# A change to a kernel

A Trainium2 kernel in raw Bass. Each change is traced through the code before it is run; then its result is given, and at the end why.

## The inputs

From the reference program:

~~~python
D_MODEL = 1024
BATCH = 1
SEQ = 256
DEPTH = 2
MEM_TOKENS = 256
HEAD_DIM = 64
MIX_WIDTH = D_MODEL
MEM_HEADS = 4
MEM_WIDTH = MEM_HEADS * HEAD_DIM
MAIN_WIDTH = MIX_WIDTH - MEM_WIDTH
S5_GROUP_DIM = 16
S5_GROUPS = MAIN_WIDTH // S5_GROUP_DIM
S5_STATE = 64
S5_DT_MIN = 0.001
S5_DT_MAX = 0.1
MOBA_HEADS = MAIN_WIDTH // HEAD_DIM
MOBA_KV_HEADS = 4
MOBA_GROUP = MOBA_HEADS // MOBA_KV_HEADS
KV_WIDTH = MOBA_KV_HEADS * HEAD_DIM
MOBA_BLOCK = 256
MOBA_TOP_BLOCKS = 3
MOBA_Q_CHUNK = 16
D_FF_DENSE = 256 * ((8 * D_MODEL // 3 + 255) // 256)
N_EXPERTS = 8
TOP_K = 2
D_FF_EXPERT = 7 * D_MODEL // 2
N_A_LAYERS = DEPTH // 2
RMS_EPS = 1e-6
NEG_INF = -1e30
kernel_name = "yoco_s5_moba_mem_moe_trunk"
~~~

The reference program's inputs, by name, type and shape:

~~~text
x: float32 [1, 256, 1024]
mem: float32 [1, 256, 1024]
l0_mix_norm: float32 [1024]
l0_w_in: float32 [1024, 1024]
l0_s5_lam_re: float32 [48, 64]
l0_s5_lam_im: float32 [48, 64]
l0_s5_log_dt: float32 [48]
l0_s5_b_re: float32 [48, 64, 16]
l0_s5_b_im: float32 [48, 64, 16]
l0_s5_c_re: float32 [48, 16, 64]
l0_s5_c_im: float32 [48, 16, 64]
l0_s5_d: float32 [768]
l0_s5_w_glu: float32 [768, 768]
l0_s5_b_glu: float32 [768]
l0_mem_norm: float32 [1024]
l0_w_mem_k: float32 [1024, 256]
l0_w_mem_v: float32 [1024, 256]
l0_mem_q_gain: float32 [64]
l0_mem_k_gain: float32 [64]
l0_w_out: float32 [1024, 1024]
l0_ffn_norm: float32 [1024]
l0_ffn_w_gate: float32 [1024, 2816]
l0_ffn_w_up: float32 [1024, 2816]
l0_ffn_w_down: float32 [2816, 1024]
kv_norm: float32 [1024]
kv_w_k: float32 [1024, 256]
kv_w_v: float32 [1024, 256]
kv_k_gain: float32 [64]
l1_mix_norm: float32 [1024]
l1_w_in: float32 [1024, 1024]
l1_moba_q_gain: float32 [64]
l1_mem_norm: float32 [1024]
l1_w_mem_k: float32 [1024, 256]
l1_w_mem_v: float32 [1024, 256]
l1_mem_q_gain: float32 [64]
l1_mem_k_gain: float32 [64]
l1_w_out: float32 [1024, 1024]
l1_ffn_norm: float32 [1024]
l1_moe_router: float32 [1024, 8]
l1_moe_w_gate: float32 [8, 1024, 3584]
l1_moe_w_up: float32 [8, 1024, 3584]
l1_moe_w_down: float32 [8, 3584, 1024]
~~~

## The kernel

This version passes the check below. Parts that the changes do not touch are left out, as marked.

~~~python
import math
import numpy as np
import concourse.bass as bass
from concourse import mybir
from contextlib import ExitStack
P = 128
T = 256
TM = T // P
D = 1024
KT = D // P
HD = 64
GROUPS, GDIM, NSTATE = 48, 16, 64
MAIN = GROUPS * GDIM
PAIRS = GROUPS // 2
STEPS = 8
CHUNKS = T // STEPS
# ... lines 17 to 31 left out
def trunk(nc, w, out):
# ... lines 33 to 35 left out
    with ctx:
        ctx.enter_context(nc.allow_non_contiguous_dma(reason="short head gain vectors"))
        sems = {}
        def S(name):
            if name not in sems:
                sems[name] = ctx.enter_context(nc.semaphore(name))
            return sems[name]
# ... lines 43 to 46 left out
        def at(off, *shape, rows=P, row0=0):
            n = int(np.prod(shape))
            assert off >= RING_END or off + n <= RING_END
            v = ring[row0:row0 + rows, off:off + n] if off < RING_END else work[row0:row0 + rows, off - RING_END:off - RING_END + n]
            if len(shape) == 2:
                v = v.rearrange("p (a b) -> p a b", a=shape[0])
            if len(shape) == 3:
                v = v.rearrange("p (a b c) -> p a b c", a=shape[0], b=shape[1])
            return v
# ... lines 56 to 72 left out
        take_c = cut(C0, 53200)
        kT0 = take_c(4, T, rows=HD)
        kT1 = take_c(2, T)
        take_c(2 * T)
        vM = [take_c(TM, 256), take_c(TM, 256)]
        ident = take_c(P)
        iota = take_c(CAP)
        gT = take_c(G_ROWS)
        hg = take_c(5)
        hgk = take_c(1)
        gp = take_c(3)
        mh = take_c(32)
        ss = take_c(4)
        rs = take_c(4)
        hss = take_c(64)
        hrs = take_c(64)
# ... lines 89 to 95 stand in the diff
        GWC, GC = take_c(TM, 1), take_c(1)
        Tm = at(18432, 2, STEPS * PAIRS * GDIM)
        Tj = Tm.rearrange("p g (k j o) -> p g j k o", k=STEPS, j=PAIRS)
        Bm = at(18432, 2, PAIRS, P)
        KX = 24576
        W0bd = at(KX, 2, PAIRS, 32)
        prod = at(KX + 1536, 2, 4, 2 * P)
        MD = at(KX + 3584, PAIRS, GDIM, rows=32)
# ... lines 104 to 115 stand in the diff
        misc = cut(8192, 12288)
        braw = misc(2, PAIRS, GDIM)
        cT = misc(2, PAIRS, GDIM)
        cnat = misc(2, 3, P)
        Dbc = misc(PAIRS, GDIM, rows=32)
        mask16 = misc(GDIM, rows=32)
# ... lines 122 to 133 left out
        MKR = [at(8192 + 3000, TM, 256), at(C0 + 4 * T, TM, 256)]
        sqk = at(KX + 1536, 512)
        PB0, PT0, QT0 = at(HS0, 4, 2 * T), at(A0, 4, 2 * T), at(KX, 4, T, rows=HD)
# ... lines 137 to 252 left out
        def unit(pe, key, b, turn=None):
            n = uses[b]
            uses[b] += 1
            units[key] = (b, n)
            if turn is not None:
                pe.wait_ge(bank_free[b], turn.value(n, PER[b]))
            elif n:
                pe.wait_ge(bank_free[b], n)
            return PS[b]
        def ready(ins, key):
            ins.then_inc(bank_full[units[key][0]], 1)
        def got(eng, key, turn=None):
            b, n = units[key]
            eng.wait_ge(bank_full[b], n + 1 if turn is None else turn.value(n + 1, PER[b]))
            return PS[b]
        def free(ins, key):
            ins.then_inc(bank_free[units[key][0]], 1)
        def read_out(eng, key, turn=None):
            b, n = units[key]
            eng.wait_ge(bank_free[b], n + 1 if turn is None else turn.value(n + 1, PER[b]))
# ... lines 273 to 280 left out
        def part_free(eng, n, turn, key):
# ... lines 282 to 284 left out
            else:
                eng.wait_ge(S("part_used"), turn.count("part_used", sum(r not in ends_bank for r in range(n + 1))))
# ... lines 287 to 295 left out
        def f_free(eng, n):
            if n in f_bank:
                got(eng, f_bank[n])
            else:
                eng.wait_ge(S("f_used"), sum(r not in f_bank for r in range(n + 1)))
        item_done = {}
        def consumed(eng, n):
            if NAMES[n] in f_last:
                f_free(eng, f_last[NAMES[n]])
            else:
                b, use = item_done[NAMES[n]]
                eng.wait_ge(bank_full[b], use + 1)
# ... lines 308 to 314 left out
        def weights_there(eng, name):
            i = NAMES.index(name)
            eng.wait_ge(full[slot_of(i)], need[i])
# ... lines 318 to 322 left out
        def _(pe):
            mm = nc.tensor.matmul
# ... lines 325 to 355 left out
            def idle_products(b, n):
                pe.wait_ge(bank_free[b], uses[b])
                for _ in range(n):
                    mm(PS[b][:, 0:P], lhsT=ident, rhs=ident, start=True, stop=True)
# ... lines 360 to 399 left out
            for q in range(4):
# ... lines 401 to 404 left out
                ready(last, ("memT", q))
            proj_half("win0b", HT, "win0", 1, (0, 1, 2, 3), None, {0: (6, cm, "cm"), 5: (7, pw, "pw")})
            pe.wait_ge(S("ld_c"), 64)
            for ri in range(2):
                p = unit(pe, ("cT", ri), 4 + ri)
                for a in range(3):
                    last = transpose(p[:, a * P:(a + 1) * P], cnat[:, ri, a])
                ready(last, ("cT", ri))
            def proj_kv(name, src, tag, banks, ahead=None):
                s = item(name)
                for m in range(TM):
                    p = unit(pe, (tag, m), banks[m])
                    for h in range(2):
                        for k in range(KT):
                            if ahead and m == 0 and h == 0:
                                ahead(k)
                            last = mm(p[:, h * 256:(h + 1) * 256], lhsT=src[:, k, m * P:(m + 1) * P],
                                      rhs=s[:, h * 2048 + k * 256:h * 2048 + (k + 1) * 256],
                                      start=(k == 0 and h == 0), stop=(k == KT - 1), skip_group_check=True)
                    ready(last, (tag, m))
# ... lines 425 to 428 left out
            pe.wait_ge(S("u5_act"), STEPS // 2)
            pe.wait_ge(S("u5_dve"), STEPS // 2)
            for n in range(12):
                if n % 4 == 0:
                    p = unit(pe, ("Ug", n // 4), n // 4)
                    for a in range(16):
                        g = n * 4 + a
                        last = nc.tensor.transpose(p[:, a * CHUNKS:(a + 1) * CHUNKS], U5[:, g], ident[CHUNKS:2 * CHUNKS, CHUNKS:2 * CHUNKS])
                    ready(last, ("Ug", n // 4))
                if n == 0:
                    pe.wait_ge(S("s5_w"), 12)
                ri, jq = n // 6, n % 6
                p = unit(pe, ("Bm", n), 4 + n % 2)
                for a in range(4):
                    last = transpose(p[:, a * P:(a + 1) * P], Wt[:, ri, jq * 4 + a])
                ready(last, ("Bm", n))
            for n in range(3):
                read_out(pe, ("Ug", n))
            vb = [unit(pe, ("V", n), n) for n in range(3)]
            for j in range(PAIRS):
                if j % 4 == 0:
                    for ri in range(2):
                        read_out(pe, ("Bm", 6 * ri + j // 4))
                for ri in range(2):
                    b, c0 = (vb[ri], j * CHUNKS) if j < 16 else (vb[2], (ri * 8 + j - 16) * CHUNKS)
                    for g2 in range(2):
                        last = mm(b[g2 * 64:(g2 + 1) * 64, c0:c0 + CHUNKS], lhsT=Bm[:, ri, j, g2 * 64:(g2 + 1) * 64],
                                  rhs=Ug[:, g2 * PAIRS + j], start=True, stop=True, skip_group_check=True)
                        if j == 15 and g2 == 1:
                            ready(last, ("V", ri))
            ready(last, ("V", 2))
            pe.wait_ge(S("s5_w0"), 4)
# ... lines 461 to 477 stand in the diff
                    p = unit(pe, ("mkT", l, m), banks[m])
                    if l:
                        for h in range(2):
                            last = transpose(p[:, h * P:(h + 1) * P], mkrow(l, m)[:, h * P:(h + 1) * P])
                    else:
# ... lines 483 to 489 stand in the diff
                    last = transpose(p[0:HD, h * P:(h + 1) * P], HS[:, m, MAIN + h * HD:MAIN + (h + 1) * HD])
                ready(last, ("q0T", m))
            def attention(tag, heads, masked, pbuf, pt_sb, banks):
                LB, PB = banks
                ng = len(heads) // 2
                def logits(n):
                    ps = [unit(pe, (tag, "L", n, a), LB[2 * (n % 2) + a]) for a in range(2)]
                    for m in range(TM):
                        for a in range(2):
                            if masked(2 * n + a):
                                o = m * T + m * P
                                mm(ps[a][:, o:o + P], lhsT=IDB[:, :], rhs=MSKB[:, :], start=(m == 0), stop=False,
                                   skip_group_check=True)
                    for m in range(TM):
                        for a in range(2):
                            _, q, k, _, _ = heads[2 * n + a]
                            nk = P * (m + 1) if masked(2 * n + a) else T
                            last = mm(ps[a][:, m * T:m * T + nk], lhsT=q[:, m * P:(m + 1) * P], rhs=k[:, 0:nk],
                                      start=(m == 0 and not masked(2 * n + a)), stop=True, skip_group_check=True)
                            if m == TM - 1:
                                ready(last, (tag, "L", n, a))
                def flip(n):
                    for a in range(2):
                        pe.wait_ge(S(tag + "_p"), 2 * n + a + 1)
                        p = unit(pe, (tag, "PT", n, a), PB[(2 * n + a) % len(PB)])
# ... lines 515 to 521 left out
                        ready(last, (tag, "PT", n, a))
                def outs(n):
                    for a in range(2):
                        read_out(pe, (tag, "PT", n, a))
                    p = unit(pe, (tag, "O", n), PB[2 * n % len(PB)])
                    for kt_ in range(TM):
                        for a in range(2):
                            m0 = P if kt_ and masked(2 * n + a) else 0
                            last = mm(p[64 * a:64 * a + 64, m0:T], lhsT=heads[2 * n + a][3][:, kt_],
                                      rhs=pt_sb[:, (n % 2) * 2 + a, kt_ * T:(kt_ + 1) * T - m0],
                                      start=(kt_ == 0), stop=(kt_ == TM - 1), skip_group_check=True)
                    ready(last, (tag, "O", n))
                return logits, flip, outs, ng
# ... lines 535 to 561 stand in the diff
            sb_ = item("glub")
            for n in range(6):
                s, n0, wn = (sa, n * P, 512) if n < 4 else (sb_, (n - 4) * P, 256)
                p = unit(pe, ("glu", n), 4 + n % 4)
                for k in range(6):
                    last = mm(p[:, 0:T], lhsT=s[:, k * wn + n0:k * wn + n0 + P], rhs=GT6[:, k], start=(k == 0), stop=(k == 5))
                ready(last, ("glu", n))
# ... lines 569 to 587 left out
            def flip_cols(tag, q, b, parts):
                p = unit(pe, ("T" + tag, q), b)
# ... lines 590 to 593 left out
                ready(last, ("T" + tag, q))
            wide("wout0a", "wout0", 0, (0, 1), (0, 1), (CTH0, CTL0), "wout0", state_space_and_memory)
            mem_keys(1, (6, 7))
# ... lines 597 to 601 left out
            for n, (kind, c, j) in enumerate(fparts):
                nf = FCH[c] // P
                if kind == "g" and j == 0:
                    hp = [unit(pe, ("h", c, f), f) for f in range(nf)]
                if kind == "d" and j == 0:
                    pe.wait_ge(S("hid_lo"), c + 1)
                    if c == 0:
                        acc = [unit(pe, ("ffn", b), 4 + b) for b in range(4)]
# ... lines 610 to 612 left out
                if n == 4:
                    pe.wait_ge(S("ones_f"), 1)
                    pe.wait_ge(S("dg"), 1)
                    p = unit(pe, "rsb", 6)
# ... lines 617 to 630 left out
                else:
                    h, kpp = "gu".index(kind), PART // FCH[c]
                    for kk_ in range(kpp):
# ... lines 634 to 636 left out
                        for f in range(nf):
                            o = kk_ * FCH[c] + f * P
                            last = three(hp[f][:, h * T:(h + 1) * T], [w_[:, o:o + P] for w_ in hl],
                                         [HTHL[:, x, k] for x in range(2)], h == 0 and k == 0, k == KT - 1,
                                         skip_group_check=True)
# ... lines 642 to 721 left out
            def gather(turn, key):
                for b in range(2):
                    p = unit(pe, (key, "xg", b), 7 - b, turn)
                    for kk_ in range(4):
                        k = 4 * b + kk_
                        for m in range(TM):
                            last = mm(p[:, kk_ * CAP:(kk_ + 1) * CAP], lhsT=HS[:, m, k * P:(k + 1) * P],
                                      rhs=PICK[:, m], start=(kk_ == 0 and m == 0), stop=(m == TM - 1),
                                      skip_group_check=True)
# ... lines 731 to 740 left out
            def expert(turn, key):
# ... lines 742 to 751 left out
                for n in range(NPT):
# ... lines 753 to 755 left out
                    if kind == "d":
# ... lines 757 to 761 left out
                        for f in (2 * j, 2 * j + 1):
                            for b in range(2):
                                o = f % 2 * D + b * 512
                                last = three(acc[b][0:CAP, :], (AT[c % 2][:, 0, f], AT[c % 2][:, 1, f]),
                                             [w_[:, o:o + 512] for w_ in hl],
                                             c == 0 and f == 0, c == NC_E - 1 and f == 3)
                                if c == NC_E - 1 and f == 3:
                                    ready(last, (key, "y", b))
                    else:
                        if j == 0:
                            p = unit(pe, (key, "gu", c, "gu".index(kind)), 2 * (c % 2) + "gu".index(kind), turn)
                        hl = part(n)
                        for a in range(4):
                            k = 4 * j + a
                            last = three(p[0:CAP, :], (XG[:, 0, k], XG[:, 1, k]),
                                         [w_[:, a * 512:(a + 1) * 512] for w_ in hl], k == 0, k == KT - 1)
# ... lines 778 to 780 left out
                        if j == 1:
                            ready(last, (key, "gu", c, "gu".index(kind)))
# ... lines 783 to 788 left out
                    if n == GT_AT:
                        pe.wait_ge(S("pgate"), turn.count("pgate", 1))
                        p2 = unit(pe, (key, "gt"), 7, turn)
                        for m in range(TM):
                            transpose(p2[0:CAP, m * P:(m + 1) * P], PICK[:, m])
                        for m in range(TM):
                            last = mm(p2[0:CAP, T:T + 1], lhsT=PICK[:, m], rhs=GWC[:, m], start=(m == 0), stop=(m == TM - 1),
                                      skip_group_check=True)
                        ready(last, (key, "gt"))
# ... lines 798 to 800 left out
            idle_products(7, 7)
# ... lines 802 to 804 left out
            idle_products(5, 4)
# ... lines 806 to 813 left out
                for n, m in SC_AT.values():
                    scatter(Turn(end, first), (key, "end"), None, n, m)
            pe.wait_ge(S("flag"), 1)
            over = pe.value_load(flag[0:1, 0:1], min_val=0, max_val=1)
            passes("main", 0, NE)
# ... lines 819 to 824 stand in the diff
                consumed(sp, n)
            def e_used(turn, q, key):
                part_free(sp, 2 * q + 1, turn, key)
            def load_static(n):
                for dst, src in stream[n][1]:
                    sp.dma_start(dst(at(slot_of(n) * SLOT, SLOT)), src).then_inc(full[slot_of(n)], 16)
            for m in range(TM):
                sp.dma_start(XS[:, m], w["x"][0, m * P:(m + 1) * P, :]).then_inc(S(f"ld_x{m}"), 16)
            def load(dst, src, sem):
                sp.dma_start(dst, src).then_inc(S(sem), 16)
            for n in range(NA):
# ... lines 836 to 848 stand in the diff
                    if n >= 6:
                        got(sp, ("m0", "L", 1, 1) if s == NSLOT - 1 else ("yT", 2))
                load_static(n)
                if n == 0:
                    for ri, name in enumerate(("l0_s5_b_re", "l0_s5_b_im")):
                        for g2 in range(2):
                            load(braw[g2 * 64:(g2 + 1) * 64, ri], w[name][g2 * PAIRS:(g2 + 1) * PAIRS].rearrange("j p i -> p j i"), "ld_b")
                if n == 1:
                    for m in range(TM):
                        sp.dma_start(MEMR[:, m], w["mem"][0, m * P:(m + 1) * P, :]).then_inc(S(f"ld_mem{m}"), 16)
                    for ri, name in enumerate(("l0_s5_c_re", "l0_s5_c_im")):
                        for g2 in range(2):
                            load(cnat[:, ri, :, g2 * 64:(g2 + 1) * 64],
                                 w[name][g2 * PAIRS:(g2 + 1) * PAIRS].rearrange("(a jj) o p -> (jj o) a p", a=3), "ld_c")
                    for g2 in range(2):
                        load(Dbc[g2 * GDIM:(g2 + 1) * GDIM], w["l0_s5_d"][g2 * PAIRS * GDIM:(g2 + 1) * PAIRS * GDIM]
                             .rearrange("(a j o) -> a j o", a=1, o=GDIM).to_broadcast([GDIM, PAIRS, GDIM]), "ld_d")
                    for n, name in enumerate(("l0_mem_q_gain", "l0_mem_k_gain", "l1_mem_q_gain", "l1_mem_k_gain", "l1_moba_q_gain")):
                        for g2 in range(2):
                            load(hg[g2 * HD:(g2 + 1) * HD, n:n + 1], w[name].rearrange("(p a) -> p a", a=1), "ld_hg")
                    for g2 in range(2):
                        load(hgk[g2 * HD:(g2 + 1) * HD], w["kv_k_gain"].rearrange("(p a) -> p a", a=1), "ld_hg")
                    load(ROUT, w["l1_moe_router"].rearrange("(k p) e -> p k e", p=P), "ld_router")
                if NAMES[n] == "memkv1":
                    for h in range(2):
                        for m in range(TM):
                            read_out(sp, ("win0", h, m))
                    for s in range(STEPS):
                        for m in range(TM):
                            sp.dma_start(U4[m * 16:(m + 1) * 16, s], HS[s:P:STEPS, m, 0:MAIN]).then_inc(S(f"u_step{s}"), 16)
            def load_expert(e, q):
                kind, c = items[q]
                slot = at(e_slot(q) * SLOT, SLOT)
                if kind == "d":
                    src = w["l1_moe_w_down"][bass.ds(e, 1), c * 512:(c + 1) * 512, :].rearrange("e (k p) n -> p (e k) n", p=P)
                    sp.dma_start(slot.rearrange("p (k n) -> p k n", n=D), src).then_inc(full[e_slot(q)], 16)
                else:
                    src = w["l1_moe_w_gate" if kind == "g" else "l1_moe_w_up"][bass.ds(e, 1), :, c * 512:(c + 1) * 512] \
                        .rearrange("e (k p) n -> p (e k) n", p=P)
                    sp.dma_start(slot.rearrange("p (k n) -> p k n", n=512), src).then_inc(full[e_slot(q)], 16)
# ... lines 889 to 900 left out
            def passes(key, first, end):
                with sp.Fori(first, end - 1) as i:
# ... lines 903 to 906 left out
            sp.wait_ge(S("flag"), 1)
            over = sp.value_load(flag[0:1, 0:1], min_val=0, max_val=1)
            passes("main", 0, NE)
            for n, m in SC_AT.values():
                read_out(sp, (("main", "end"), "sc", n, m))
                sp.dma_start(out[0, m * P:(m + 1) * P, n * 512:(n + 1) * 512],
                             XS[:, m, n * 512:(n + 1) * 512]).then_inc(S("stored"), 16)
            with sp.If(over > 0):
                first_items(Turn(NE - 1, 0), NE - 1, EARLY, NSLOT, "main")
                passes("over", NE, PASSES * NE)
                sp.wait_ge(S("x_final"), 1)
                sp.dma_start(out[0].rearrange("(m p) n -> p m n", p=P), XS).then_inc(S("stored_over"), 16)
                sp.wait_ge(S("stored_over"), 16)
            sp.wait_ge(S("stored"), 64)
        @block.gpsimd
        def _(pool):
            g = nc.gpsimd
            n_chain = [0]
            def link(ins):
                n_chain[0] += 1
                ins.then_inc(S("pool_chain"), 1)
                pool.wait_ge(S("pool_chain"), n_chain[0])
# ... lines 929 to 934 left out
            def root(tag, n, src, dst, width):
                pool.wait_ge(S("ss_" + tag), n)
                link(g.tensor_scalar(src, src, 1.0 / width, EPS, ALU.mult, ALU.add))
                g.tensor_tensor(dst, src, mh[:, 0:src.shape[-1]], ALU.pow).then_inc(S("rs_" + tag), 1)
# ... lines 939 to 941 left out
            link(g.tensor_tensor(mask16, ident[0:32, 0:GDIM], ident[0:32, GDIM:32], ALU.add))
            g.tensor_tensor(MD, Dbc, mask16.unsqueeze(1).to_broadcast([32, PAIRS, GDIM]), ALU.mult).then_inc(S("skip"), 1)
            link(g.memset(W0bd, 0.0))
            def complex_sums(dst, tag, n0, ops):
                for n in range(PAIRS // 2):
                    pool.wait_ge(S("prods"), 4 * (n0 + n + 1))
                    b = (n0 + n) % 2
                    for ri in range(2):
                        last = g.tensor_tensor(dst[:, ri, 2 * n:2 * n + 2], prod[:, b, 2 * ri].rearrange("p (j c) -> p j c", j=2),
# ... lines 951 to 953 left out
            complex_sums(Wt, "w", 0, (ALU.subtract, ALU.add))
            pool.wait_ge(S("s5_w"), 12)
            for ri in range(2):
                for g2 in range(2):
                    g.tensor_copy(W0bd[g2 * 64:(g2 + 1) * 64, ri, :, g2 * GDIM:(g2 + 1) * GDIM],
# ... lines 959 to 973 stand in the diff
                link(g.tensor_copy(CTH0[:, n], CT[:, n]))
                g.tensor_tensor(CTL0[:, n], CT[:, n], CTH0[:, n].bitcast(fp), ALU.subtract).then_inc(S("ct0_lo"), 1)
            def o_halves(tag, n, dst, k, low):
                read_out(pool, (tag, "O", n))
                link(g.tensor_copy(dst[:, k], CT[:, k]))
                g.tensor_tensor(low[:, k], CT[:, k], dst[:, k].bitcast(fp), ALU.subtract).then_inc(S(tag + "_ct"), 1)
# ... lines 980 to 995 left out
            def out_weights(name, c0, n):
                hi_, lo_, x = weight_part(name, c0, n)
# ... lines 998 to 1002 left out
            root("kvh", 1, hss[:, 0:8], hrs[:, 0:8], HD)
            for c in range(2, 4):
                out_weights("wout1a", c * PART, PART).then_inc(S("wout1_lo"), 1)
            root("q1a", 2, hss[:, 8:24], hrs[:, 8:24], HD)
            root("q1b", 2, hss[:, 24:40], hrs[:, 24:40], HD)
# ... lines 1008 to 1011 left out
        def _(act):
            ac = nc.scalar.activation
            def load(dst, src, sem):
                act.dma_start(dst, src).then_inc(S(sem), 16)
# ... lines 1016 to 1022 left out
            def square(src, tag, col, ld=None):
                for m in range(TM):
                    if ld:
                        act.wait_ge(S(f"{ld}{m}"), 16)
                    ac((at(12288, TM, D) if src is MEMR else HS)[:, m], src[:, m], ACT.Square,
                       accum_out=ss[:, col + m:col + m + 1]).then_inc(S("ss_" + tag), 1)
            def scale_rows(src, tag, col, done):
                act.wait_ge(S("rs_" + tag), 1)
                for m in range(TM):
                    ac(HS[:, m], src[:, m], ACT.Copy, scale=rs[:, col + m:col + m + 1]).then_inc(S(done), 1)
# ... lines 1033 to 1042 left out
            free(ac(gT, p[:, 0:G_ROWS], ACT.Copy), "gT")
            read_out(act, "gT")
            def gains_out(key, q, outs):
                p = got(act, (key, q))
                for dst, row in outs:
                    for a in range(2):
                        k = 2 * q + a
                        last = ac(dst[:, k], p[:, a * T:(a + 1) * T], ACT.Copy, scale=gT[:, row + k:row + k + 1])
# ... lines 1051 to 1054 left out
            def kv_out(tag, col, rows, vals):
                for m in range(TM):
                    p = got(act, (tag, m))
                    ac(rows(m), p[:, 0:256], ACT.Copy, scale=rs[:, col + m:col + m + 1])
                    free(ac(vals(m), p[:, 256:512], ACT.Copy, scale=rs[:, col + m:col + m + 1]), (tag, m))
            act.wait_ge(S("rs_mem"), 1)
            act.wait_ge(S("rs_x0"), 1)
            def win0_out(h):
                for m in range(TM):
                    p = got(act, ("win0", h, m))
                    free(ac(HS[:, m, h * 512:(h + 1) * 512], p[:, :], ACT.Copy, scale=rs[:, 2 + m:3 + m]), ("win0", h, m))
# ... lines 1066 to 1069 left out
            for ri in range(2):
                p = got(act, ("cT", ri))
                free(ac(cT[:, ri], p[:, 0:PAIRS * GDIM], ACT.Copy, scale=1.0 if ri == 0 else -1.0), ("cT", ri))
            for s in range(0, STEPS, 2):
                act.wait_ge(S(f"u_step{s}"), 32)
                ac(U5[:, :, s * GDIM:(s + 1) * GDIM], U4[:, s].rearrange("p (g i) -> p g i", i=GDIM), ACT.Copy).then_inc(S("u5_act"), 1)
            kv_out("mkv0", 0, lambda m: mkrow(0, m), lambda m: vM[0][:, m])
            for n in range(12):
                if n % 4 == 0:
                    p = got(act, ("Ug", n // 4))
                    free(ac(Ug[:, n * 4:n * 4 + 16], p[:, :].rearrange("p (a c) -> p a c", a=16), ACT.Copy), ("Ug", n // 4))
                p = got(act, ("Bm", n))
                ri, jq = n // 6, n % 6
                free(ac(Bm[:, ri, jq * 4:jq * 4 + 4], p[:, :].rearrange("p (a c) -> p a c", a=4), ACT.Copy), ("Bm", n))
            for n in range(3):
                p = got(act, ("V", n))
# ... lines 1086 to 1095 stand in the diff
                for m in range(TM):
                    p = got(act, ("mkT", l, m))
                    if l:
                        cp = ac(kT1[:, :, m * P:(m + 1) * P], p[:, 0:2 * P].rearrange("p (h t) -> p h t", h=2), ACT.Copy,
                                scale=gp[:, 1:2])
                    else:
# ... lines 1102 to 1111 stand in the diff
                ac(Xbd[g2 * 64:(g2 + 1) * 64, 1, :, g2 * 32 + 1:g2 * 32 + 32], VX[g2 * 64:(g2 + 1) * 64, 1, :, 0:31],
                   ACT.Copy).then_inc(S("xbd"), 1)
            def weights_hi(name, stage, c):
                if c == 0:
                    weights_there(act, name)
                hi_, _, x = weight_part(name, c * PART, PART)
                ac(hi_, x, ACT.Copy).then_inc(S(stage + "_hi"), 1)
# ... lines 1119 to 1129 left out
                return PS[units[(tag, "L", n, a)][0]]
            def pt_out(tag, n, pt, masked):
                for a in range(2):
                    p = got(act, (tag, "PT", n, a))
                    d = pt[:, (n % 2) * 2 + a]
# ... lines 1135 to 1150 stand in the diff
                        softmax("m0", i, PB0, lambda h: False, M0_HEADS)
                if n >= 2:
                    act.wait_ge(S("ct0"), n - 1)
                p = got(act, ("glu", n))
                free(ac(SIG[:, n % 2], p[:, 0:T], ACT.Sigmoid, bias=gT[:, G_BGLU + n:G_BGLU + n + 1]), ("glu", n))
# ... lines 1156 to 1165 left out
            def norm(tag, col, parts, rows=True):
# ... lines 1167 to 1169 left out
                if tag == "f0":
                    mem_keys_out(1)
                if rows:
                    scale_rows(XS, tag, col, "rows_" + tag)
            def f_hi(n):
# ... lines 1175 to 1180 left out
                ac(FPART[:, n % NFP, 0], at(slot_of(it) * SLOT + j * PART, PART), ACT.Copy).then_inc(S("f_hi"), 1)
# ... lines 1182 to 1186 left out
            mem_keys_out(1)
            for q in range(4):
                p = got(act, ("Tf0", q))
                for a in range(2):
                    k = 2 * q + a
                    last = ac(HTHL[:, 0, k], p[:, a * T:(a + 1) * T], ACT.Copy, scale=gT[:, G_FFN0 + k:G_FFN0 + k + 1])
# ... lines 1193 to 1199 left out
            for n in range(NFP, len(fparts) + NFP):
# ... lines 1201 to 1208 left out
                if n - NFP in f_bank and fparts[n - NFP][0] == "u":
# ... lines 1210 to 1213 left out
                    ac(HIDHL[:, c % 2, 0, 0:nf], HID0[:, 0:nf], ACT.Copy).then_inc(S("hid_hi"), 1)
# ... lines 1215 to 1261 left out
            def hi(n, q_turn):
# ... lines 1263 to 1265 left out
                ac(w_hi(n), at(e_slot(q) * SLOT + j * HALF, HALF), ACT.Copy).then_inc(S("hi"), 1)
# ... lines 1267 to 1284 left out
            def expert(turn, key):
                later = Turn(turn.i + 1, turn.start)
                for s in range(NPT):
# ... lines 1288 to 1295 left out
                    if k in FLIP_AT:
                        p = got(act, (key, "aT", FLIP_AT[k]), turn)
                        ac(AT[FLIP_AT[k] % 2][:, 0].rearrange("p f t -> p (f t)"), p[:, 0:4 * CAP], ACT.Copy).then_inc(S("hi_small"), 1)
# ... lines 1299 to 1324 left out
        def _(dve):
            v = nc.vector
            n_chain = [0]
            def link(ins):
                n_chain[0] += 1
                ins.then_inc(S("dve_chain"), 1)
                dve.wait_ge(S("dve_chain"), n_chain[0])
                return ins
# ... lines 1333 to 1358 left out
            tsc(kk, t0, -1.0, math.pi / 2, ALU.mult, ALU.add).then_inc(S("ang"), 1)
# ... lines 1360 to 1377 left out
            def cmul(dr, di, ar, ai_, br, bi, n):
                w0, w1 = (x[:, 0:n * P].rearrange("p (n c) -> p n c", n=n) for x in (u0, u1))
# ... lines 1380 to 1395 left out
            def products(bank, key, x, n0, combos, tag, between=None):
                p = got(dve, key)
                fac = p[:, 0:16 * PAIRS].rearrange("p (r n j) -> p r j n", r=2, n=8)
                for n in range(PAIRS // 2):
# ... lines 1400 to 1404 left out
                    for q, (fri, xri) in enumerate(combos):
                        last = tt(prod[:, t % 2, q].rearrange("p (j n i) -> p j n i", j=2, n=8),
                                  fac[:, fri, 2 * n:2 * n + 2].unsqueeze(3).to_broadcast([P, 2, 8, GDIM]),
                                  x[:, xri, 2 * n:2 * n + 2].unsqueeze(2).to_broadcast([P, 2, 8, GDIM]), ALU.mult)
# ... lines 1409 to 1412 left out
            def head_norm(rows, nh, tag, c0, sq, done):
                sqv = sq.rearrange("p (h d) -> p h d", d=HD)
                k = 0
                for r, n in rows:
                    last = tt(sqv[:, k:k + n], r, r, ALU.mult)
                    k += n
                link(last)
                v.tensor_reduce(out=hss[:, c0:c0 + nh], in_=sqv[:, 0:nh], axis=AX.X, op=ALU.add).then_inc(S("ss_" + tag), 1)
                if done is None:
                    return
                dve.wait_ge(S("rs_" + tag), 1)
                k = c0
                for r, n in rows:
                    last = tt(r, r, hrs[:, k:k + n].unsqueeze(2).to_broadcast([P, n, HD]), ALU.mult)
                    k += n
                last.then_inc(S(done), 1)
            def heads_of(x):
                return x.rearrange("p (h d) -> p h d", d=HD)
            def steps_and_squares():
                for s in range(1, STEPS, 2):
                    dve.wait_ge(S(f"u_step{s}"), 32)
                    v.tensor_copy(U5[:, :, s * GDIM:(s + 1) * GDIM], U4[:, s].rearrange("p (g i) -> p g i", i=GDIM)).then_inc(S("u5_dve"), 1)
# ... lines 1435 to 1439 left out
                head_norm([(heads_of(HS[:, m, MAIN:D]), 4) for m in range(TM)], 8, "q0", 16, sq0, None)
            for ri in range(2):
                read_out(dve, ("cT", ri))
            read_out(dve, "gT")
            p, last = products(7, "q_pw", cT, 12, ((0, 0), (1, 1), (0, 1), (1, 0)), "ca", steps_and_squares)
            for o, (a, b) in enumerate(((0, 1), (1, 0))):
                re = p[:, 7 * PAIRS:8 * PAIRS]
                im = p[:, 15 * PAIRS:16 * PAIRS]
                cp = v.tensor_copy(A8[:, o, o], re)
                if o == 0:
# ... lines 1450 to 1473 stand in the diff
                    c = 2 * a
                    if masked(2 * n + a):
                        v.tensor_reduce(out=snm[:, n % 2, c:c + 1], in_=p[:, 0:P], axis=AX.X, op=ALU.max, negate=True)
                        last = v.tensor_reduce(out=snm[:, n % 2, c + 1:c + 2], in_=p[:, T:2 * T], axis=AX.X, op=ALU.max,
                                               negate=True)
# ... lines 1479 to 1493 left out
            def weights_lo(name, stage, h, c):
                dve.wait_ge(S(stage + "_hi"), 4 * h + c + 1)
                hi_, lo_, x = weight_part(name, c * PART, PART)
                tt(lo_, x, hi_.bitcast(fp), ALU.subtract).then_inc(S(stage + "_lo"), 1)
            def o_out(tag, n, heads):
# ... lines 1499 to 1508 stand in the diff
            for n in range(6):
                if n == 2:
                    dve.wait_ge(S("rs_q0"), 1)
                    maxima("m0", 0, no, M0_HEADS)
                    maxima("m0", 1, no, M0_HEADS)
# ... lines 1514 to 1524 left out
            def residual(keys):
                for h, m, key in keys:
                    p = got(dve, key)
                    x = XS[:, m, h * 512:(h + 1) * 512]
                    free(tt(x, x, p[:, :], ALU.add), key)
            def cols_out(tag, outs):
                for q in (0, 2):
                    p = got(dve, ("T" + tag, q))
                    for dst, row in outs:
                        for a in range(2):
                            k = 2 * q + a
                            last = tsc(dst[:, k], p[:, a * T:(a + 1) * T], gT[:, row + k:row + k + 1], None, ALU.mult)
# ... lines 1537 to 1686 left out
            tt(LG, LG, vt[:, 0:2].unsqueeze(2).to_broadcast([P, TM, NE]), ALU.subtract).then_inc(S("rt_d"), 1)
# ... lines 1688 to 1794 left out
~~~

## The check

Each version is built for the chip and then run in the instruction-level simulator with its race detector on. The run must end, and the outputs must be finite and agree with the reference within bounds. A version can fail by a data race, a semaphore race, a deadlock, NaN or inf, wrong values, a read of memory that it has not written, or a refusal by the build. The simulator fills memory that was never written with NaN and refuses most reads of bytes that still belong to an earlier tile.

## Change 1, to the kernel above

~~~diff
--- before.py
+++ after.py
@@ -89,7 +89,7 @@
         snm = take_c(2, 4)
         ssum = take_c(2, 4)
         srec = take_c(2, 4)
-        A8 = take_c(2, 2, PAIRS)
+        take_c(2, 2, PAIRS)
         ROUT = take_c(KT, NE)
         flag = take_c(1).bitcast(i32)
         POS, GW, vt = take_c(TM, PASSES * NE + 1), take_c(TM, PASSES * NE), take_c(14)
@@ -104,12 +104,16 @@
         Ug = at(HT0, GROUPS, CHUNKS)
         VX = at(CT0, 2, PAIRS, CHUNKS)
         stp = at(HT0 + 1536, 2, 2, PAIRS)
+        SB, SL = 8, CHUNKS // 8
+        stb = at(16384, 2, 2 * PAIRS, SB)
+        A8P = at(16384 + 768, SL, 2 * 2 * PAIRS)
         sq0 = at(CT0 + 1536, 512)
         CA = at(A0, 2, PAIRS, P)
         Wt = at(B0, 2, PAIRS, P)
         Kst = at(B0, STEPS, PAIRS, GDIM, rows=32)
         U4 = at(18432, STEPS, MAIN, rows=CHUNKS)
         U5 = at(18432, GROUPS, P, rows=CHUNKS, row0=CHUNKS)
+        A8 = A8P[:, 0].rearrange("p (o i j) -> p o i j", o=2, i=2)
         Ysb = at(B0, STEPS, PAIRS * GDIM, rows=64)
         Xbd = at(B0 + 3072, 2, PAIRS, 64)
         GT6 = at(32768, 6, T)
@@ -461,17 +465,19 @@
             pe.wait_ge(S("s5_ca"), 12)
             for ri in range(2):
                 read_out(pe, ("cT", ri))
+            kb = [unit(pe, ("K", n), 4 + n) for n in range(2)]
             for jq in range(6):
-                p = unit(pe, ("K", jq), 4 + jq % 2)
-                for a in range(4):
-                    j = jq * 4 + a
-                    for ri in range(2):
-                        mm(p[0:32, a * P:a * P + GDIM], lhsT=W0bd[:, ri, j], rhs=cT[:, ri, j],
-                           start=(a == 0 and ri == 0), stop=(ri == 1), skip_group_check=True)
-                    for ri in range(2):
-                        last = mm(p[0:32, a * P + GDIM:(a + 1) * P], lhsT=W0bd[:, ri, j], rhs=CA[:, ri, j, 0:7 * GDIM],
-                                  start=False, stop=(ri == 1), skip_group_check=True)
-                ready(last, ("K", jq))
+                c0 = jq % 4 * P
+                for ri in range(2):
+                    for a in range(4):
+                        mm(kb[jq // 4][32 * a:32 * a + 32, c0:c0 + GDIM], lhsT=W0bd[:, ri, jq * 4 + a], rhs=cT[:, ri, jq * 4 + a],
+                           start=(jq % 4 == 0 and ri == 0), stop=(ri == 1), skip_group_check=True)
+                for ri in range(2):
+                    for a in range(4):
+                        last = mm(kb[jq // 4][32 * a:32 * a + 32, c0 + GDIM:c0 + P], lhsT=W0bd[:, ri, jq * 4 + a],
+                                  rhs=CA[:, ri, jq * 4 + a, 0:7 * GDIM], start=False, stop=(ri == 1), skip_group_check=True)
+                if jq in (3, 5):
+                    ready(last, ("K", jq // 4))
             def mem_keys(l, banks):
                 pe.wait_ge(S(f"mk{l}_rows"), 1)
                 for m in range(TM):
@@ -483,7 +489,6 @@
                         for h in range(4):
                             last = transpose(p[0:HD, h * P:(h + 1) * P], mkrow(l, m)[:, h * HD:(h + 1) * HD])
                     ready(last, ("mkT", l, m))
-            mem_keys(0, (4, 5))
             for m in range(TM):
                 p = unit(pe, ("q0T", m), m)
                 for h in range(4):
@@ -535,27 +540,33 @@
             lg, fl, ou, ng = attention("m0", M0_HEADS, lambda h: False, PB0, PT0, ((0, 1, 2, 3), (6, 7)))
             proj_kv("memkv1", MT[1], "mkv1", (6, 7))
             pe.wait_ge(S("tm"), 16 * 16)
-            yb = [unit(pe, ("Y", n), n) for n in range(6)]
-            for j in range(PAIRS):
-                for g2 in range(2):
-                    mm(yb[j // 4][g2 * 32:(g2 + 1) * 32, (j % 4) * P:(j % 4 + 1) * P], lhsT=Ug[:, g2 * PAIRS + j],
-                       rhs=Tj[:, g2, j], start=(j % 4 == 0), stop=False, skip_group_check=True)
+            yb = [unit(pe, ("Y", n), n) for n in range(3)]
+            for n in range(3):
+                for a in range(4):
+                    for jh in range(2):
+                        j = 8 * n + 4 * jh + a
+                        for g2 in range(2):
+                            r0 = 64 * jh + 32 * g2
+                            mm(yb[n][r0:r0 + 32, a * P:(a + 1) * P], lhsT=Ug[:, g2 * PAIRS + j], rhs=Tj[:, g2, j],
+                               start=(a == 0), stop=False, skip_group_check=True)
             pe.wait_ge(S("xbd"), 4)
-            for j in range(PAIRS):
-                for ri in range(2):
-                    last = mm(yb[j // 4][0:64, (j % 4) * P:(j % 4 + 1) * P], lhsT=Xbd[:, ri, j], rhs=CA[:, ri, j],
-                              start=False, stop=(ri == 1), skip_group_check=True)
-                if j % 4 == 3:
-                    ready(last, ("Y", j // 4))
-            idle_products(6, 3)
-            for n in range(6):
+            for n in range(3):
+                for a in range(4):
+                    for ri in range(2):
+                        for jh in range(2):
+                            j = 8 * n + 4 * jh + a
+                            last = mm(yb[n][64 * jh:64 * jh + 64, a * P:(a + 1) * P], lhsT=Xbd[:, ri, j], rhs=CA[:, ri, j],
+                                      start=False, stop=(ri == 1), skip_group_check=True)
+                ready(last, ("Y", n))
+            mem_keys(0, (4, 5))
+            for n in range(3):
+                pe.wait_ge(S("y_act"), n + 1)
                 read_out(pe, ("Y", n))
-            for n in range(3):
                 p = unit(pe, ("yT", n), 6 + n % 2)
                 for k in range(STEPS):
                     last = transpose(p[:, k * 64:(k + 1) * 64], Ysb[:, k, n * P:(n + 1) * P], 64)
                 ready(last, ("yT", n))
-            idle_products(0, 3)
+            idle_products(3, 3)
             for n in range(3):
                 read_out(pe, ("yT", n))
             sa = item("glua")
@@ -819,6 +830,13 @@
             with pe.If(over > 0):
                 pe.wait_ge(S("gate_zero"), 1)
                 passes("over", NE, PASSES * NE)
+        def toeplitz(eng, g2):
+            eng.wait_ge(S("kst_d"), 1)
+            eng.wait_ge(S("tm_zero"), 1)
+            Kr, row = Kst.rearrange("p k j o -> p (k j o)"), PAIRS * GDIM
+            for k in range(STEPS):
+                eng.dma_start(Tm[k * GDIM:(k + 1) * GDIM, g2, k * row:STEPS * row],
+                              Kr[g2 * GDIM:(g2 + 1) * GDIM, 0:(STEPS - k) * row]).then_inc(S("tm"), 16)
         @block.sync
         def _(sp):
             def used(n):
@@ -836,13 +854,7 @@
                 s = slot_of(n)
                 prev = [q for q in range(n) if slot_of(q) == s]
                 if NAMES[n] == "glub":
-                    sp.wait_ge(S("kst_d"), 1)
-                    sp.wait_ge(S("tm_zero"), 1)
-                    Kr, row = Kst.rearrange("p k j o -> p (k j o)"), PAIRS * GDIM
-                    for k in range(STEPS):
-                        for g2 in range(2):
-                            sp.dma_start(Tm[k * GDIM:(k + 1) * GDIM, g2, k * row:STEPS * row],
-                                         Kr[g2 * GDIM:(g2 + 1) * GDIM, 0:(STEPS - k) * row]).then_inc(S("tm"), 16)
+                    toeplitz(sp, 0)
                 if prev:
                     used(prev[-1])
                 else:
@@ -959,15 +971,14 @@
                                   Wt[g2 * 64:(g2 + 1) * 64, ri, :, 7 * GDIM:8 * GDIM]).then_inc(S("s5_w0"), 1)
                     pool.wait_ge(S("s5_w0"), 2 * ri + g2 + 1)
             complex_sums(CA, "ca", 12, (ALU.add, ALU.subtract))
+            got(pool, ("V", 2))
+            g.memset(Tm, 0.0).then_inc(S("tm_zero"), 1)
+            g.memset(Xbd, 0.0).then_inc(S("xbd_zero"), 1)
+            for n in range(2):
+                read_out(pool, ("K", n))
+            g.tensor_tensor(Kst[:, 0], Kst[:, 0], MD, ALU.add).then_inc(S("kst_d"), 1)
             root("q0", 1, hss[:, 16:24], hrs[:, 16:24], HD)
             root("mk0", 1, hss[:, 0:8], hrs[:, 0:8], HD)
-            got(pool, ("Bm", 11))
-            g.memset(Xbd, 0.0).then_inc(S("xbd_zero"), 1)
-            got(pool, ("V", 2))
-            g.memset(Tm, 0.0).then_inc(S("tm_zero"), 1)
-            for jq in range(6):
-                read_out(pool, ("K", jq))
-            g.tensor_tensor(Kst[:, 0], Kst[:, 0], MD, ALU.add).then_inc(S("kst_d"), 1)
             root("mk1", 1, hss[:, 8:16], hrs[:, 8:16], HD)
             for n in range(6):
                 pool.wait_ge(S("ct0"), n + 1)
@@ -1086,10 +1097,14 @@
                 dst, src = (VX[:, n, 0:16], p[:, :].rearrange("p (j c) -> p j c", c=CHUNKS)) if n < 2 else \
                     (VX[:, :, 16:24], p[:, :].rearrange("p (r j c) -> p r j c", r=2, c=CHUNKS))
                 free(ac(dst, src, ACT.Copy), ("V", n))
-            for jq in range(6):
-                p = got(act, ("K", jq))
-                free(ac(Kst[:, :, jq * 4:jq * 4 + 4], p[0:32, :].rearrange("p (a k o) -> p k a o", a=4, k=STEPS), ACT.Copy), ("K", jq))
-            act.wait_ge(S("gp"), 3)
+            for n in range(2):
+                p = got(act, ("K", n))
+                nq = (4, 2)[n]
+                for a in range(4):
+                    j0 = 16 * n + a
+                    last = ac(Kst[:, :, j0:j0 + 4 * nq - 3:4],
+                              p[32 * a:32 * a + 32, 0:nq * P].rearrange("p (q k o) -> p k q o", q=nq, k=STEPS), ACT.Copy)
+                free(last, ("K", n))
             def mem_keys_out(l):
                 for m in range(TM):
                     got(act, ("mkT", l, m))
@@ -1102,10 +1117,10 @@
                         cp = ac(kT0[:, :, m * P:(m + 1) * P], p[0:HD, :].rearrange("p (h t) -> p h t", h=4), ACT.Copy,
                                 scale=gp[0:HD, 0:1])
                     free(cp, ("mkT", l, m))
-            mem_keys_out(0)
             for m in range(TM):
                 p = got(act, ("q0T", m))
                 free(ac(QT0[:, :, m * P:(m + 1) * P], p[0:HD, :].rearrange("p (h t) -> p h t", h=4), ACT.Copy), ("q0T", m))
+            toeplitz(act, 1)
             act.wait_ge(S("scan"), 1)
             act.wait_ge(S("xbd_zero"), 1)
             for g2 in range(2):
@@ -1135,16 +1150,18 @@
                     nk = T + P if masked(2 * n + a) else 2 * T
                     free(ac(d[:, 0:nk], p[:, 0:nk], ACT.Copy), (tag, "PT", n, a))
             kv_out("mkv1", 0, lambda m: mkrow(1, m), lambda m: vM[1][:, m])
-            for n in range(1, 6, 2):
+            for n in range(3):
                 p = got(act, ("Y", n))
-                free(ac(Ysb[:, :, n * 64:(n + 1) * 64].rearrange("p k (a o) -> p k a o", a=4),
-                        p[0:64, :].rearrange("p (a k o) -> p k a o", a=4, k=STEPS), ACT.Copy), ("Y", n))
+                ac(Ysb[:, :, n * P + 64:(n + 1) * P].rearrange("p k (a o) -> p k a o", a=4),
+                   p[64:128, :].rearrange("p (a k o) -> p k a o", a=4, k=STEPS), ACT.Copy).then_inc(S("y_act"), 1)
             for n in range(3):
                 p = got(act, ("yT", n))
                 for g2 in range(2):
                     last = ac(GT6[:, g2 * 3 + n].rearrange("p (c k) -> p c k", k=STEPS),
                               p[:, :].rearrange("p (k g c) -> p g c k", k=STEPS, g=2)[:, g2], ACT.Gelu_apprx_tanh)
                 free(last, ("yT", n))
+            act.wait_ge(S("gp"), 3)
+            mem_keys_out(0)
             for n in range(6):
                 if n == 2:
                     for i in range(2):
@@ -1450,24 +1467,49 @@
                     free(cp, "q_cm")
                 last = tsc(A8[:, o, 1 - o], im, -1.0 if o == 0 else 1.0, None, ALU.mult)
             free(last, "q_pw")
+            def power_rows(w0, n):
+                return A8P[:, w0:w0 + n].rearrange("p w (o k j) -> p (w o) k j", o=2, k=2)
+            def next_powers(w0, n, step):
+                m2 = power_rows(step, 1)
+                prods_ = stb.rearrange("p o ij b -> p (o ij b)")
+                t0_, t1_ = (prods_[:, q * 192:q * 192 + n * 96].rearrange("p (r i j) -> p r i j", r=2 * n, i=2) for q in range(2))
+                for k, t_ in enumerate((t0_, t1_)):
+                    last = tt(t_, power_rows(w0, n)[:, :, k].unsqueeze(2).to_broadcast([P, 2 * n, 2, PAIRS]),
+                              m2[:, k].unsqueeze(1).to_broadcast([P, 2 * n, 2, PAIRS]), ALU.mult)
+                link(last)
+                link(tt(power_rows(w0 + step + 1, n), t0_, t1_, ALU.add))
+            for n in range(3):
+                read_out(dve, ("V", n))
+            read_out(dve, "q_pw")
+            next_powers(0, 1, 0)
+            next_powers(0, 2, 1)
+            XB = VX.rearrange("p i j (b r) -> p (i j) b r", r=SL)
+            def carry(w_, b0, nb, src, dst):
+                t_ = stb[:, :, :, 0:nb]
+                h_ = t_.rearrange("p o (i j) b -> p o i j b", i=2)
+                link(tt(t_, A8P[:, w_].rearrange("p (o ij) -> p o ij", o=2).unsqueeze(3).to_broadcast([P, 2, 2 * PAIRS, nb]),
+                        src.unsqueeze(1).to_broadcast([P, 2, 2 * PAIRS, nb]), ALU.mult))
+                link(tt(h_[:, :, 0], h_[:, :, 0], h_[:, :, 1], ALU.add))
+                d_ = dst.rearrange("p (o j) b -> p o j b", o=2)
+                return link(tt(d_, d_, h_[:, :, 0], ALU.add))
+            for r in range(1, SL):
+                carry(0, 0, SB, XB[:, :, :, r - 1], XB[:, :, :, r])
+            for b in range(1, SB - 1):
+                carry(SL - 1, b, 1, XB[:, :, b - 1:b, SL - 1], XB[:, :, b:b + 1, SL - 1])
+            for r in range(SL - 1):
+                carry(r, 1, SB - 1, XB[:, :, 0:SB - 1, SL - 1], XB[:, :, 1:SB, r])
+            v.memset(stp[:, 0, 0, 0:1], 0.0).then_inc(S("scan"), 1)
+            dve.wait_ge(S("xbd_zero"), 1)
+            for g2 in range(2):
+                v.tensor_copy(Xbd[g2 * 64:(g2 + 1) * 64, 0, :, g2 * 32 + 1:g2 * 32 + 32],
+                              VX[g2 * 64:(g2 + 1) * 64, 0, :, 0:31]).then_inc(S("xbd"), 1)
             dve.wait_ge(S("ld_hg"), 192)
             for n, (a, b) in enumerate(((hg[:, 0:1], hg[:, 1:2]), (hg[:, 2:3], hg[:, 3:4]), (hg[:, 4:5], hgk))):
                 tsc(gp[:, n:n + 1], a, b, SCALE, ALU.mult, ALU.mult).then_inc(S("gp"), 1)
             for m in range(TM):
                 read_out(dve, ("mkv0", m))
             dve.wait_ge(S("s5_ca"), 12)
-            head_norm([(heads_of(MKR[0].rearrange("p a b -> p (a b)")), 8)], 8, "mk0", 0, sqk, "mk0_rows")
-            for n in range(3):
-                read_out(dve, ("V", n))
-            for c in range(1, CHUNKS - 1):
-                link(tt(stp, A8, VX[:, :, :, c - 1].unsqueeze(1).to_broadcast([P, 2, 2, PAIRS]), ALU.mult))
-                link(tt(stp[:, :, 0], stp[:, :, 0], stp[:, :, 1], ALU.add))
-                link(tt(VX[:, :, :, c], VX[:, :, :, c], stp[:, :, 0], ALU.add))
-            v.memset(stp[:, 0, 0, 0:1], 0.0).then_inc(S("scan"), 1)
-            dve.wait_ge(S("xbd_zero"), 1)
-            for g2 in range(2):
-                v.tensor_copy(Xbd[g2 * 64:(g2 + 1) * 64, 0, :, g2 * 32 + 1:g2 * 32 + 32],
-                              VX[g2 * 64:(g2 + 1) * 64, 0, :, 0:31]).then_inc(S("xbd"), 1)
+            head_norm([(heads_of(MKR[0].rearrange("p a b -> p (a b)")), 8)], 8, "mk0", 0, sqk, None)
             def maxima(tag, n, masked, heads):
                 for a in range(2):
                     p = got(dve, (tag, "L", n, a))
@@ -1499,10 +1541,14 @@
                 p = got(dve, (tag, "O", n))
                 free(v.tensor_copy(CT[:, heads[2 * n][4]], p[:, 0:T]), (tag, "O", n))
             no = lambda h: False
-            for n in range(0, 6, 2):
+            for n in range(3):
                 p = got(dve, ("Y", n))
-                free(v.tensor_copy(Ysb[:, :, n * 64:(n + 1) * 64].rearrange("p k (a o) -> p k a o", a=4),
+                free(v.tensor_copy(Ysb[:, :, n * P:n * P + 64].rearrange("p k (a o) -> p k a o", a=4),
                                    p[0:64, :].rearrange("p (a k o) -> p k a o", a=4, k=STEPS)), ("Y", n))
+                if n == 0:
+                    dve.wait_ge(S("rs_mk0"), 1)
+                    r = heads_of(MKR[0].rearrange("p a b -> p (a b)"))
+                    tt(r, r, hrs[:, 0:8].unsqueeze(2).to_broadcast([P, 8, HD]), ALU.mult).then_inc(S("mk0_rows"), 1)
             for m in range(TM):
                 read_out(dve, ("mkv1", m))
             head_norm([(heads_of(MKR[1].rearrange("p a b -> p (a b)")), 8)], 8, "mk1", 8, sq0, "mk1_rows")
~~~

### Trace

1. Hunks in order.
 - Layout: `A8` leaves the `take_c` area. `stb` takes ring words 16384..17151, `A8P` 17152..17535, and `A8` becomes `A8P[:, 0]`.
 - PE, K: six units become two (banks 4, 5), with rows 32a. `mem_keys(0, (4, 5))` leaves this place.
 - PE, Y: six banks become three (0..2), with rows 64jh+32g2. `mem_keys(0)` comes after Y, a `y_act` wait is new, and the idle products change.
 - Toeplitz DMAs: one g2 half on sync, the other on the scalar queue, both on `tm`.
 - Pool: V wait, both memsets, K readout and `kst_d` now precede `root("q0")` and `root("mk0")`.
 - ACT: strided Kst copies, `toeplitz(act, 1)`, upper-half Y copies, and `mem_keys_out(0)` after yT.
 - DVE: blocked scan using powers, head norm split in two, lower-half Y copies.

2. K in PSUM. For jq=0, a=0..3, ri=0, the matmuls write `kb[0][32a:32a+32, 0:16]` with start true. Each clears only its own bank × quadrant. ri=1 adds. The CA product writes columns 16..127 with `start=False`: bits are clear, so ri=0 overwrites and ri=1 adds. For jq=1 (c0=128), the first write has start false onto clear bits and overwrites. jq=4 has `jq % 4 == 0`, opening bank 5; jq=5 uses c0=128. Output starts 0/32/64/96 are legal column tiles. `ready` fires at jq=3 and 5, and matmuls complete in program order. The groups hold.

3. Do the strided Kst slices have the right length? n=0, nq=4, a=3: `3:16:4` gives 3, 7, 11, 15. n=1, nq=2, a=3: `19:24:4` gives 19, 23. PSUM block q of bank n is jq=4n+q, so j=16n+4q+a, as written. The last copy frees the bank, and ACT is FIFO. Pool waits for both `read_out(pool, ("K", n))` before adding MD. Kst overlays Wt: PE waited `s5_w0` for Pool's Wt reads, and PE's own Bm transposes precede K.

4. Scan powers. `next_powers(0, 1, 0)`: t0[r,i]=M[r,0]M[0,i], t1[r,i]=M[r,1]M[1,i]; their sum goes to row 0+0+1=1, M². `next_powers(0, 2, 1)` multiplies rows 0, 1 by M² and writes rows 2, 3: M³, M⁴. Scratch is 0..191 and 192..383 of 768 words. Is A8 complete before the first product? The products need a wait after the A8 writes, and `read_out(dve, "q_pw")` waits on the last A8 write, which follows the others in the FIFO. Each product pair is followed by `link(last)`, and the sum is linked too.

5. Scan carries. SL=4, SB=8. The local pass, r=1..3, does x[b,r] += M·x[b,r−1] for all eight blocks. The boundary pass, b=1..6, does x[b,3] += M⁴·x[b−1,3] with `A8P[:, 3]`. The final pass, r=0..2, uses `A8P[:, r]`=M^(r+1) from x[b−1,3] for b=1..7. Chunk 5 is block 1, r=1: local value plus M²·x[0,3], correct. Chunk 31 misses its carry, but both Xbd copies read `0:31`. `b0` is unused because the slices already carry it. Operands have three free dimensions, [2,48,nb] and [2,24,nb]. Each product, reduction and update is linked, so no read is stale.

6. Who else owns 16384..17535? Tm and U4 begin at 18432; KX begins at 24576. First-use loads for n>=6 wait for `("yT", 2)` or the m0 logits, after the scan. The positions of `MEMR`, `MT`, `A0`, `B0` and DVE temporaries are left out. In particular, `proj_kv("memkv1", MT[1], ...)` reads after the scan may start. No printed line puts it there, so this remains unread risk.

7. Y. For n=0, a=0, the four (jh,g2) matmuls start separate quadrants 0, 32, 64, 96. At a=1 start is false onto clear bits. Xbd products then add over rows 64jh..64jh+63 with both quadrants' bits set. Columns: jh=0 is j=8n..8n+3, Ysb `n*P:n*P+64`; jh=1 is the next 64. That covers n=0 (j 0..7), n=1 (8..15), n=2 (16..23).

8. Can ACT and DVE collide reading one Y bank? ACT reads `p[64:128]`, DVE `p[0:64]`. The Trainium skill's PSUM page says collisions are per bank × quadrant, and different quadrants run clean. They write disjoint columns of Ysb. Only DVE increments `bank_free`, but PE waits `S("y_act") >= n + 1` as well before each yT, so later logits in banks 0..2 follow both readers.

9. Toeplitz. `tm` receives 8×16 from each queue; the only shown wait is 16*16=256, the full total, so no partial mix can satisfy it. Destinations differ in g2, and within a half by partition group. Each queue waits `kst_d` and `tm_zero`. Ysb overlays Kst, but Y completes only after PE saw all 256. The Tm memset follows V 2, hence PE's reads of Bm. The Xbd memset follows PE's Wt reads, and Pool's W0bd copies were waited individually.

10. Cycle check. Pool's K wait needs PE K (`s5_ca`, already posted) and ACT. ACT reaches toeplitz after K and q0T, and needs Pool's `kst_d`. DVE's scan needs V and `q_pw`; `xbd_zero` comes before Pool's K wait. DVE then posts `ss_mk0`, and Pool posts `rs_mk0` after `kst_d`. PE's `mem_keys(0)` waits `mk0_rows`, posted by DVE after Y 0; Y was issued before it. Banks 4, 5 were freed by K. ACT drains yT before mkT, while PE's yT banks 6, 7 do not need mkT. No cycle closes.

11. Moving mem_keys later: does kT0 reach the logits in time? `read_out(yT, 2)` no longer covers it. But `("glu", 0)` and `("glu", 1)` take banks 4 and 5, and their `bank_free` counts include mkT 0 and 1, freed by ACT's kT0 copies. No printed logits call comes before the glu loop, so kT0 is likely ordered. ACT waits `gp >= 3` before scaling.

12. MKR[0] at 11192..11703 now lives longer. A first load into that slot waits at least for yT 2, behind mem_keys(0) on PE; slots used earlier could not have held misc. The split norm keeps its order: squares linked, reduce posts `ss_mk0`, `rs_mk0` waited, multiply posts `mk0_rows`. `sqk` overlays prod after `s5_ca` 12. QT0 overlays W0bd after K, since q0T follows on PE.

13. `idle_products(3, 3)` waits for every earlier release of bank 3, now unused by Y; PE order covers the next logits. The removed idle calls posted nothing.

14. Weighing: no printed line yields a fault. The riskiest new access is the kT0 copy after yT. The unseen overlay at 16384 is the remaining doubt, along with the simulator's treatment of split-quadrant reads. The forecast is a pass.

Verdict before the run: it passes the check (chance of passing: 80 in 100).

### Result

The version passed the check. It also gave the right result on a Trainium2 chip.

## Why change 1 passed

A near version failed with a data race:

~~~text
RaceCondition: Single-core race (core 0)
WRITE(ring_49) without proper synchronization with prior op READ(ring_49) which is PE instruction #599, but this WRITE is only synchronized with PE instructions through #598. The current op is SDMA packets on HWDGE queue of SP (qSPDynamicHW) engines 0,1,2,3,4,5,6,7,8,9,10,11,12,13,14,15 (#59 on engine 0).
Prior Instruction I-769 :  PE Matmult wait:S[bank_free4]>=11 out=[dt.float32@bank4_set:[[512, 64], [1, 128]]] in=[dt.float32@work_50_set+23552:[[24528, 128], [1, 128]], dt.float32@ring_49_set+11192:[[28672, 128], [1, 64]]] start_tensor_calc=True stop_tensor_calc=True is_transpose=True tile_size=(128, 64) tile_position=(0, 0) 
[cut]
~~~

From that version to this one:

~~~diff
--- before.py
+++ after.py
@@ -559,5 +559,5 @@
                                       start=False, stop=(ri == 1), skip_group_check=True)
                 ready(last, ("Y", n))
-            idle_products(5, 3)
+            mem_keys(0, (4, 5))
             for n in range(3):
                 pe.wait_ge(S("y_act"), n + 1)
@@ -567,5 +567,5 @@
                     last = transpose(p[:, k * 64:(k + 1) * 64], Ysb[:, k, n * P:(n + 1) * P], 64)
                 ready(last, ("yT", n))
-            mem_keys(0, (4, 5))
+            idle_products(3, 3)
             for n in range(3):
                 read_out(pe, ("yT", n))
~~~

The easiest thing to break is the life of `MKR[0]`, `at(8192 + 3000, TM, 256)`, ring words 11192 to 11703. The change makes PE read it later, and the sync queue refills that ring. A first load into a slot with no earlier user is released, for `n >= 6`, by `got(sp, ("m0", "L", 1, 1) if s == NSLOT - 1 else ("yT", 2))`. That wait names yT and not the memory keys. It protects them only because `mem_keys(0, (4, 5))` now stands before the yT loop: matmuls complete in program order, as the Trainium skill's TensorE page states, so the last yT signal implies that the `mkrow` transposes are done.

The near version issued `mem_keys(0, (4, 5))` after that signal. Its message fits: PE #599 is a transpose reading `ring_49_set+11192` into bank 4 with 64 output rows, which is the `p[0:HD, ...]` form in `mem_keys`. The SP write is ordered only through #598, likely the last yT transpose. The write's destination item is not printed, so it is likely the first load of the slot holding those words.

In the kernel before change 1, `mem_keys(0, (4, 5))` stood right after the K products, ahead of yT. The move from `idle_products(5, 3)` to `idle_products(3, 3)` writes only its own bank and does not order this read.

The trace in hindsight. The forecast was right. Step 12 decided it: "A first load into that slot waits at least for yT 2, behind mem_keys(0) on PE" is the protection whose absence the near run shows. Its tail, "slots used earlier could not have held misc", is a guess, since the slot map is left out. Step 14 ranked the kT0 copy as riskiest; the near run points to the MKR[0] read instead. The kT0 order in step 11 holds, through `read_out(pe, ("mkT", 0, m))` on banks 4 and 5 before the first logits. Recounted: `stb` 768 words, `A8P` 384, MKR[0] 512, `tm` 256. Step 6 rested on left-out placements; the pass on simulator and chip gives no sign of an overlap at 16384. The split-quadrant Y reads of step 8 passed both as well.

To carry over. When a read of a buffer inside a reused ring is moved later on PE, find the wait that releases the DMA overwriting it and check that the signal it names is still issued after that read.
